# A change to a kernel

A Trainium2 kernel in raw Bass for eight cores. Each change is traced through the code before it is run; then its result is given, and at the end why.

## The inputs

From the reference program:

~~~python
D_MODEL = 1024
BATCH = 1
SEQ = 2048
DEPTH = 1
CONV_WIDTH = D_MODEL
CONV_K = 3
MLA_HEADS = 8
QK_NOPE = 128
QK_ROPE = 64
V_HEAD = 128
Q_LORA = 384
KV_LORA = 256
MLA_WIDTH = MLA_HEADS * V_HEAD
ROPE_THETA = 10000.0
Q_BLOCK = 128
EPS = 1e-6
_SEGMENTS = [CONV_WIDTH, CONV_WIDTH, CONV_WIDTH, CONV_WIDTH,
             Q_LORA, KV_LORA, QK_ROPE, MLA_WIDTH,
             D_MODEL, D_MODEL]
N_IN = int(sum(_SEGMENTS))
SPLIT_POINTS = [int(v) for v in np.cumsum(_SEGMENTS)[:-1]]
kernel_name = "hybrid_conv_mla_gated_merge"
_drawn_inputs = setup_inputs
def setup_inputs(seed: int = 0) -> dict:
    key = jax.random.key(seed)
    ks = jax.random.split(key, 20)
    f32 = jnp.float32
    def w(k, shape, fan_in):
        return jax.random.normal(k, shape, f32) * (fan_in ** -0.5)
    def gain(k, shape):
        return 1.0 + 0.01 * jax.random.normal(k, shape, f32)
    x = jax.random.normal(ks[0], (BATCH, SEQ, D_MODEL), f32)
    c = jax.random.normal(ks[1], (BATCH, D_MODEL), f32)
    positions = jnp.broadcast_to(jnp.arange(SEQ, dtype=jnp.int32)[None, :], (BATCH, SEQ))
    return {
        "x": x,
        "c": c,
        "positions": positions,
        "w_ada": w(ks[2], (DEPTH, D_MODEL, 3 * D_MODEL), D_MODEL) * 0.1,
        "b_ada": 0.01 * jax.random.normal(ks[3], (DEPTH, 3 * D_MODEL), f32),
        "g_pre": gain(ks[4], (DEPTH, D_MODEL)),
        "w_in": w(ks[5], (DEPTH, D_MODEL, N_IN), D_MODEL),
        "conv_w": w(ks[6], (DEPTH, CONV_K, CONV_WIDTH), CONV_K),
        "w_conv_out": w(ks[7], (DEPTH, CONV_WIDTH, D_MODEL), CONV_WIDTH),
        "g_q": gain(ks[8], (DEPTH, Q_LORA)),
        "w_uq": w(ks[9], (DEPTH, Q_LORA, MLA_HEADS * (QK_NOPE + QK_ROPE)), Q_LORA),
        "g_kv": gain(ks[10], (DEPTH, KV_LORA)),
        "w_ukv": w(ks[11], (DEPTH, KV_LORA, MLA_HEADS * (QK_NOPE + V_HEAD)), KV_LORA),
        "w_mla_out": w(ks[12], (DEPTH, MLA_WIDTH, D_MODEL), MLA_WIDTH),
        "w_out": w(ks[13], (DEPTH, D_MODEL, D_MODEL), D_MODEL),
        "g_post": gain(ks[14], (DEPTH, D_MODEL)),
    }
def setup_inputs(seed=0):
    import zlib
    import numpy as np
    out = dict(_drawn_inputs(seed))
    spreads = {}
    factors = {'b_ada': 5.474,
     'g_pre': 8.0,
     'g_q': 22.993,
     'w_uq': 6.15,
     'g_kv': 24.445,
     'w_ukv': 3.416,
     'w_mla_out': 3.444,
     'g_post': 64.0}
    for name, (base, spread) in spreads.items():
        noise = np.random.default_rng([zlib.crc32(name.encode()), seed]).standard_normal(out[name].shape)
        drawn = base * np.exp(spread * noise) if base else spread * noise
        out[name] = __import__('jax').numpy.asarray(drawn.astype(out[name].dtype))
    for name, factor in factors.items():
        out[name] = (out[name] * factor).astype(out[name].dtype)
    return out
~~~

## The kernel

This version passes the check below. Parts that the changes do not touch are left out, as marked.

~~~python
from contextlib import ExitStack
import numpy as np
import concourse.bass as bass
from concourse import mybir
CORES = 8
P = 128
SEQ, D = 2048, 1024
KD = D // P
SB = SEQ // P
RUN = P // CORES
OWN = SB * RUN
TB = OWN // P
CONV_K = 3
PAD = CONV_K - 1
HALO = SB * PAD
EXT = OWN + HALO
EXT_AT = [*range(0, EXT - P, P), EXT - P]
HEADS, NOPE, ROPE, VD = 8, 128, 64, 128
HALF = ROPE // 2
Q_LORA, KV_LORA = 384, 256
KQ, KL = Q_LORA // P, KV_LORA // P
KVW = KV_LORA + ROPE
EPS = 1e-6
ROPE_THETA = 10000.0
SCALE = float((NOPE + ROPE) ** -0.5)
MASKED = -3.0e38
CH = 512
# ... lines 28 to 31 left out
ACT = mybir.ActivationFunctionType
ALU = mybir.AluOpType
AX = mybir.AxisListType
C_BADA = 0
C_GPRE = C_BADA + 3 * KD
C_GQ = C_GPRE + KD
C_CONV = C_GQ + KQ
C_GPOST = C_CONV + CONV_K * KD
C_ROW = C_GPOST + KD
N_CST = C_ROW + 1
ROUND = 12582912.0
def _parts(x, bits, n):
    out = []
    for _ in range(n - 1):
        e = np.floor(np.log2(x))
        step = 2.0 ** (e - bits + 1)
        p = np.floor(x / step) * step
        out.append(float(p))
        x = x - p
    return out + [float(np.float32(x))]
TWO_PI = _parts(2.0 * np.pi, 8, 5)
TURN_STEPS = 2 + 2 * len(TWO_PI)
TAB_STEPS = 2 + 2 * TURN_STEPS + 1
TABLE = SB + TB
RAW = 4
RING, RING_F = 3, 5
RING_START = 6
START = RING + RING_START
AHEAD = 2
UNITS = []
TILES = []
FIRST = KQ + 4
H_GROUPS = [(0, 2), (2, 3), (3, 4), (4, 5), (5, 6), (6, 7), (7, 8)]
H_POOL = 7
BY_POOL = (2, 4)
START_LOW = {3: 0, 6: 1, 7: 2, 10: 3, 11: 4, 12: 5, 14: 6}
START_ROOT = 1
R_AT = 128
ADA_RAW = 7
START_LOADS = [("ada", 0), ("ada", 1), ("ada", 2), ("ada", 3), ("w1", 0), ("ada", 4), ("ada", 5), ("w1", 1), ("ada", 6),
               ("ada", 7), ("w1", 2), ("ada", 8), ("ada", 9), ("w1", 3), ("ada", 10), ("ada", 11), ("w1", 4), ("w1", 5),
               ("ada", 12), ("ada", 13), ("w1", 6), ("ada", 14), ("ada", 15), ("w1", 7), ("w1", 8)]
START_PRODUCTS = [(n, k) for n in range(3) for k in range(4)] + [(n, 4) for n in range(3)] + [(3, k) for k in range(5)] \
    + [(n, 5) for n in range(4)] + [(4, k) for k in range(6)] + [(5, k) for k in range(6)] + [(n, 6) for n in range(6)] \
    + [(6, k) for k in range(7)] + [(n, 7) for n in range(FIRST)]
EXTRA = {}
W_TILES = []
def _unit(kind, i, tile=None):
    if tile is not None and tile not in W_TILES:
        W_TILES.append(tile)
        TILES.append(tile)
    UNITS.append((kind, i, W_TILES.index(tile) if tile is not None else None))
def _plan():
    w1 = 0
    for j in range(KQ):
        _unit("qlat", j, ("w1", w1))
        w1 += 1
    for i in range(KD):
        for kind in "vcbz":
            _unit(kind, i, ("w1", w1))
            w1 += 1
            if (kind, i) == ("c", 1):
                _unit("qss", 0)
            if kind == "z" and i >= 1:
                TILES.append(("stat", 2 * (i - 1)))
                TILES.append(("stat", 2 * (i - 1) + 1))
    for kind in ("ga", "ya", "zz", "gb"):
        for j in range(KD):
            _unit(kind, j, ("w1", w1))
            w1 += 1
            if kind == "ga":
                TILES.append(("gate", j))
            if kind == "ya" and j < 2:
                TILES.append(("stat", SB - 2 + j))
            if kind == "ya" and j in (5, 6):
                _unit("gg", j - 5)
            if kind == "ga" and j in (1, 4, 7):
                _unit("kvb", j // 3)
    def keys(g):
        for a in (KL, *range(KL)):
            _unit("kt", (g, a))
    def queries(kind, half):
        for tb in range(TB):
            _unit(kind, (tb, half), ("qr", half) if kind == "qr" else None)
    for b in range(SB):
        _unit("kv", b, ("xt", b))
        if 4 <= b < SB - 1:
            EXTRA[len(UNITS) - 1] = [(b // 4 - 1, b % 4)]
        if b in (7, 11, 15):
            keys((b - 7) // 4)
        if b in (3, 7, 11, 15):
            for h in (b // 2 - 1, b // 2):
                _unit("q", h, ("uq", h // 2))
        if b in (6, 9):
            queries("qr", b // 8)
        if b in (8, 12):
            queries("qrt", b // 12)
    EXTRA[UNITS.index(("kv", SB - 1, W_TILES.index(("xt", SB - 1))))] = [(SB // 4 - 1, 0), (SB // 4 - 1, 1)]
    EXTRA[len(UNITS) - 1] = [(SB // 4 - 1, 2)]
    half = HEADS // 2
    for a, heads in ((0, range(half)), (0, range(half, HEADS)), (1, range(half, HEADS)), (1, range(half))):
        for h in heads:
            _unit("qt", (h, a), ("uk", h // 4))
        if (a, heads[0]) == (0, 0):
            keys(3)
_plan()
KW_BEHIND = [("w1", 20 + 4 * part) for part in range(KL + 1)]
LAST_GATE = [t for t in W_TILES if t[0] == "w1"][-1]
W_FINAL = len(W_TILES)
for _t in [("uv", i) for i in range(2)] + [("mo", i) for i in range(KD)] + [("wo", i) for i in range(KD)]:
    W_TILES.append(_t)
    TILES.append(_t)
UNIT_AT = {(kind, i): n for n, (kind, i, _) in enumerate(UNITS)}
TILE_AT = {t: s for s, t in enumerate(TILES)}
W_AT = {t: j for j, t in enumerate(W_TILES)}
LAST_USE = {}
for _n, (_, _, _j) in enumerate(UNITS):
    if _j is not None:
        LAST_USE[_j] = _n
N_UNITS = len(UNITS)
ROTARY = {}
for _kind, _i, _ in UNITS:
    if _kind == "qr":
        ROTARY[_i] = len(ROTARY)
def tile_width(t):
    kind = t[0]
    if kind in ("uq", "qr"):
        return 2 * Q_LORA
    return 1024
def latent_columns(i):
    n = ROPE if i == KL else P
    return slice(i * P, i * P + n), slice(i * D, i * D + KD * n), n
OL_PAIRS = [[], [0], [1], [2, 3]]
OL_EARLY = SB - 2
F_EARLY = 2
A_UNITS = [[0, 1, 2, 3], [4, 5], [6, 7]] + [[b] for b in range(8, SB)]
EXP_AHEAD = 2
CHUNKS, GROUPS = [], []
for _blocks in A_UNITS:
    _ch, _keys, _off = [], [], 0
    for _b in _blocks:
        for _c in range(_b // 4 + 1):
            _w = min(CH, (_b + 1) * P - _c * CH)
            _ch.append((_b, _c, len(_ch), _off + _c * CH, _w))
        _keys += [(_b, j, _off + j * P) for j in range(_b + 1)]
        _off += (_b + 1) * P
    CHUNKS.append(_ch)
    GROUPS.append([_keys[i:i + 4] for i in range(0, len(_keys), 4)])
CHUNK_N, BANK_USE = {}, {}
_uses = [0] * 4
# ... lines 182 to 186 left out
SCORE_USES = list(_uses)
SEGMENTS = {}
BLOCK_END = {}
# ... lines 190 to 195 left out
GROUP_N = {}
# ... lines 197 to 199 left out
GROUP_END = [max(s for (u, i, _), s in SEGMENTS.items() if GROUP_N[u, i] == n) for n in range(len(GROUP_N))]
def attention_steps():
    steps = [("scores", -1, i) for i in range(len(CHUNKS[0]))]
    late = []
    for u in range(len(A_UNITS)):
# ... lines 205 to 207 left out
        for i in range(max(len(GROUPS[u]) + 1, n_s)):
            if i < n_s:
                steps.append(("scores", u, i))
            if i < len(GROUPS[u]):
                steps.append(("turn", u, i))
# ... lines 213 to 221 left out
STEPS = attention_steps()
TURNS = {s[0:1] + s[1:]: n for n, s in enumerate(x for x in STEPS if x[0] in ("turn", "out"))}
P_LAST = {}
for _s, _n in TURNS.items():
    if _s[0] == "turn":
        P_LAST[_s[1]] = max(P_LAST.get(_s[1], 0), _n)
def build(nc, xo, xtok, pos, cst, crow, gkv, invf, hmask, wada, xall, xt, w1, kvw, uq, qr, uk, uv, mo, wo, out):
    with ExitStack() as ctx:
        sem = lambda name: ctx.enter_context(nc.semaphore(name))
        sems = lambda name, n: [sem(f"{name}{i}") for i in range(n)]
        psum = ctx.enter_context(nc.psum_tensor("psum", [P, 8, CH], F32))
        base = (nc.sbuf_base + 63) // 64 * 64
        def at(name, kib, shape, dt=F32):
            return nc.alloc_sbuf_tensor_at(name, [P] + list(shape), dt, offset=base + int(kib * 1024))
        ones = at("ones", 0, [P])
        ident = at("ident", 0.5, [P])
        ident_b = at("ident_b", 1, [P], BF16)
        mask_b = at("mask_b", 1.25, [P], BF16)
        consts = at("consts", 1.5, [N_CST])
        ada = at("ada", 1.8125, [3 * KD])
        a_col = at("a_col", 1.90625, [KD])
        g_col = at("g_col", 1.9375, [KD])
        scale_b = at("scale_b", 2.78125, [KD])
        x_ss = at("x_ss", 1.96875, [SB])
        r_tok = at("r_tok", 2.03125, [SB])
        st_t = at("st_t", 2.09375, [3, SB])
# ... lines 248 to 263 left out
        R = 13.5625
# ... lines 265 to 332 left out
        diag = at("diag", R + 76, [KD, P])
# ... lines 334 to 366 left out
        m_a_d = nc.dram_tensor("m_a_d", (P, KD, OWN), F32)
        zgate_d = nc.dram_tensor("zgate_d", (P, KD, OWN), F32)
        gate_b_d = nc.dram_tensor("gate_b_d", (P, KD, OWN), F32)
# ... lines 370 to 393 left out
        gate_done = sem("gate_done")
# ... lines 395 to 403 left out
        diag_ready = sem("diag_ready")
        stat_done = sem("stat_done")
        st_step = sem("st_step")
        st_root = sem("st_root")
# ... lines 408 to 460 left out
        def bank(n):
            return psum[:, n % 8, :]
        def wait_free(eng, n):
            eng.wait_ge(p_free[n % 8], n // 8 + 1)
        def free(ins, n):
            ins.then_inc(p_free[n % 8], 1)
        def unit(*key):
            return UNIT_AT[key]
        def w_split(j):
            if RING <= j < START:
                return start_hi[j - RING], start_lo[j - RING]
            if j < W_FINAL:
                slot = j if j < RING else (j - RING_START) % RING
                return w_hi[:, slot, :], w_lo[:, slot, :]
            f = j - W_FINAL
            return f_hi[:, f % RING_F, :], f_lo[:, f % RING_F, :]
# ... lines 477 to 491 left out
        def tile_in(eng, t):
            if t[0] == "ada":
                eng.wait_ge(ada_in[t[1] % ADA_RAW], 16 * (t[1] // ADA_RAW + 1))
                return ada_raw[t[1] % ADA_RAW][:]
            s = TILE_AT[t]
            eng.wait_ge(raw_in[s % RAW], 16 * (s // RAW + 1))
            return raw[:, s % RAW, 0:tile_width(t)]
        def stop_at(n):
            for m in range(n, -1, -1):
                if UNITS[m][2] is not None:
                    j = min(UNITS[m][2] + AHEAD, W_FINAL - 1)
                    if n < FIRST:
                        j = START + min(n, 1)
                    return TILE_AT[W_TILES[j]]
        ACT_UNITS = {}
        for n, (kind, i, _) in enumerate(UNITS):
# ... lines 508 to 510 left out
        def _(sp):
            def load_ada(i):
                if i >= ADA_RAW:
                    before = i - ADA_RAW
                    by_pool = sum(m <= before for m in BY_POOL)
                    if before in BY_POOL:
                        sp.wait_ge(prod_ready, by_pool)
                    else:
                        sp.wait_ge(ada_done, before + 1 - by_pool)
                sp.dma_start(ada_raw[i % ADA_RAW][:], wada[i]).then_inc(ada_in[i % ADA_RAW], 16)
            source = {"gate": wada, "stat": xall, "w1": w1, "xt": xt, "uq": uq, "qr": qr,
                      "uk": uk, "uv": uv, "mo": mo, "wo": wo}
            def load(s):
                kind, i = t = TILES[s]
                if s >= RAW:
                    before = TILES[s - RAW]
                    if before[0] == "gate":
                        sp.wait_ge(gate_done, before[1] + 1)
                    elif before[0] == "stat":
                        sp.wait_ge(stat_done, before[1] + 1)
                    else:
                        sp.wait_ge(wlo, W_AT[before] + 1)
                n = {"gate": 2 * KD + i}.get(kind, i)
                sp.dma_start(raw[:, s % RAW, 0:tile_width(t)], source[kind][n]).then_inc(raw_in[s % RAW], 16)
            sp.dma_start(consts[:], cst).then_inc(cst_in, 16)
            sp.dma_start(h_f[:], xo).then_inc(xo_in, 16)
            sp.dma_start(c_row[:], crow.to_broadcast([P, D])).then_inc(crow_in, 16)
# ... lines 538 to 546 left out
            for s, t in enumerate(TILES):
# ... lines 548 to 555 left out
                if t == LAST_GATE:
                    for j in range(KD):
                        wait_free(sp, unit("ya", j))
                        wait_free(sp, unit("zz", j))
                    sp.dma_start(m_a_d.ap(), m_a[:]).then_inc(ma_out, 16)
                    sp.dma_start(zgate_d.ap(), zgate[:]).then_inc(zg_out, 16)
                if t == ("xt", 4):
                    for j in range(KD):
                        wait_free(sp, unit("gb", j))
                    sp.dma_start(gate_b_d.ap(), gate_b[:]).then_inc(gb_out, 16)
                if t == ("mo", 0):
# ... lines 567 to 584 left out
        def subtract(eng, out_, x, hi):
            return eng.tensor_tensor(out_, x, hi.bitcast(F32), ALU.subtract)
        def latents(heads, late):
            blocks = slice(OL_EARLY, SB) if late else slice(0, OL_EARLY)
            cols = slice(blocks.start * RUN, blocks.stop * RUN)
            return (o_lat[:, :, heads, blocks].rearrange("p a h b r -> p a h (b r)"),
                    ol_hi[:, :, heads, cols], ol_lo[:, :, heads, cols])
        def latents_low(eng, heads, part, signal):
            x, hi, lo = latents(heads, part == HEADS // 2)
            eng.wait_ge(ol_hi_r, part + 1)
            subtract(eng, lo, x, hi).then_inc(signal, 1)
        def two_heads(pair):
            return slice(2 * pair, 2 * pair + 2)
        @blk.gpsimd
        def _(pool):
            pool.memset(ones[:], 1.0).then_inc(ready, 1)
            pool.memset(ident[:], 0.0).then_inc(ready, 1)
            pool.memset(ident_b[:], 0.0).then_inc(ready, 1)
            pool.wait_ge(ready, 3)
# ... lines 604 to 656 left out
            def product_of(m):
                x = tile_in(pool, ("ada", BY_POOL[m]))
                if m >= 1:
                    pool.wait_ge(ada_act, m)
                pool.tensor_tensor(product[:], x, c_row[:], ALU.mult).then_inc(prod_ready, 1)
            def h_low(k):
                pool.wait_ge(hhi_ready, k + 1)
                subtract(pool, h_lo[:, k, :], h_f[:, k, :], h_hi[:, k, :]).then_inc(hlo_p, 1)
# ... lines 665 to 676 left out
        def _(act):
# ... lines 678 to 682 left out
            def prepare(t):
                kind, i = t
                if kind == "stat":
                    x = tile_in(act, t)
                    if i >= 1:
                        act.wait_ge(stat_done, i)
                    act.activation(junk_a[:], x, ACT.Square, accum_out=x_ss[:, i:i + 1]).then_inc(stat_done, 1)
                elif t in W_AT:
                    j = W_AT[t]
                    x = tile_in(act, t)
                    w_buffer_free(act, j)
                    act.activation(w_split(j)[0][:, 0:tile_width(t)], x, ACT.Copy).then_inc(whi, 1)
            def product_sum(m):
                act.wait_ge(prod_ready, m + 1)
                column = BY_POOL[m] // 2 + KD * (BY_POOL[m] % 2)
                act.activation(product[:], product[:], ACT.Copy, accum_out=ada[:, column:column + 1]).then_inc(ada_act, 1)
            def h_block(k):
                g = [g for g, (first, end) in enumerate(H_GROUPS) if first <= k < end][0]
                act.wait_ge(col_step, 2 * g + 3)
                act.wait_ge(xr_ready, 1 + k // (KD // 2))
                for dst in (h_hi, h_f):
                    ins = act.activation(dst[:, k, :], h_f[:, k, :], ACT.Identity, bias=ada[:, k:k + 1],
                                         scale=a_col[:, k:k + 1])
                ins.then_inc(hhi_ready, 1)
            act.wait_ge(ro_step, 1)
            act.activation(r_o[:, 1, :], r_o[:, 0, :], ACT.Sqrt).then_inc(ro_root, 1)
            product_sum(0)
            prepare(W_TILES[0])
# ... lines 711 to 724 left out
            def y_high(i):
                act.wait_ge(y_ready, i + 1)
                act.activation(y_hi[:, i, :], y_t[:, i % 2, :], ACT.Copy).then_inc(yhi_r, 1)
            def key_extra(g, s):
                if s == 1:
                    act.wait_ge(lt_step, 5 * g + 1)
                    act.activation(kv_t[:, 1, 4 * g:4 * g + 4], kv_t[:, 0, 4 * g:4 * g + 4], ACT.Sqrt).then_inc(lt_root, 1)
                if s == 2:
                    four = slice(4 * (g % 2), 4 * (g % 2) + 4)
                    act.wait_ge(lat_n, 4 * g + 4)
                    act.activation(kn_hi[:, 4 * g:4 * g + 4, :], lat[:, four, 0:KV_LORA], ACT.Copy).then_inc(kn_hi_r, 1)
            place = START
            for n, (kind, i, _) in enumerate(UNITS):
                while place <= stop_at(n - 1 if n == unit("kv", SB - 1) else n):
                    prepare(TILES[place])
                    place += 1
                if kind == "qlat":
# ... lines 742 to 744 left out
                elif kind == "v":
                    if i == 2:
                        act.wait_ge(qs_step, 1)
                        act.activation(r_q[:, 1, :], r_q[:, 0, :], ACT.Sqrt).then_inc(qs_root, 1)
                    act.wait_ge(p_full, n + 1)
                    if i >= 2:
                        wait_free(act, unit("c", i - 2))
                    act.activation(v_t[:, i % 2, 0:OWN], bank(n)[:, 0:OWN], ACT.Copy).then_inc(u_act, 1)
                    if i == 3:
                        for k in range(KQ):
                            act.wait_ge(qn_f, k + 1)
                            act.activation(qn_hi[:, k, :], q_lat[:, k, :], ACT.Copy).then_inc(qn_hi_r, 1)
                elif kind == "c" and i == KD - 1:
                    act.wait_ge(tab_step, TAB_STEPS)
                    act.activation(s_half[:], ang[:], ACT.Sin, scale=0.5).then_inc(tab_sin, 1)
                    act.activation(sin_t[:], ang[:], ACT.Sin).then_inc(tab_sin, 1)
                elif kind == "b" and i >= 1:
                    y_high(i - 1)
                elif kind in ("z", "zz"):
                    act.wait_ge(p_full, n + 1)
                    if kind == "zz" and i < 2:
                        wait_free(act, unit("z", KD - 2 + i))
                    elif i >= 2:
                        wait_free(act, unit(kind, i - 2))
                    if kind == "z" and i >= 2:
                        act.wait_ge(y_ready, i - 1)
                    act.activation(sg_t[:, i % 2, :], bank(n)[:, 0:OWN], ACT.Sigmoid).then_inc(u_act, 1)
                elif kind in ("ga", "gb"):
                    if kind == "ga" and i == 2:
                        y_high(KD - 1)
                    act.wait_ge(p_full, n + 1)
                    dst = gate_a if kind == "ga" else gate_b
                    free(act.activation(dst[:, i, :], bank(n)[:, 0:OWN], ACT.Sigmoid), n)
                elif kind == "gg":
                    act.wait_ge(p_full, n + 1)
                    free(act.activation(gg[:, i * CH:(i + 1) * CH], bank(n), ACT.Copy), n)
                elif kind == "kvb":
                    cols, _, width = latent_columns(i)
                    act.wait_ge(p_full, n + 1)
                    free(act.activation(kv_bias[:, cols], bank(n)[:, 0:width], ACT.Copy), n)
                elif kind == "kv":
                    if i == 0:
                        act.wait_ge(st_step, 1)
                        act.activation(st_t[:, 1, :], st_t[:, 0, :], ACT.Sqrt).then_inc(st_root, 1)
                    wait_free(act, n)
                    if i >= 1:
                        act.wait_ge(lat_sq, i)
                    act.activation(junk_l[:], lat[:, i % 8, 0:KV_LORA], ACT.Square,
                                   accum_out=kv_ss[:, i:i + 1]).then_inc(lat_sq, 1)
                elif kind == "kt":
                    g, a = i
                    cols = slice(g * CH, (g + 1) * CH)
                    dst = kT_hi[:, a, cols] if a < KL else kr_hi[:, cols]
                    act.wait_ge(p_full, n + 1)
                    act.activation(dst, bank(n), ACT.Copy).then_inc(u_act, 1)
                elif kind == "q":
                    act.wait_ge(p_full, n + 1)
                    act.wait_ge(zg_out, 16)
                    act.wait_ge(ma_out, 16)
                    act.activation(qd_hi[:, i, :], bank(n)[:, 0:OWN], ACT.Copy).then_inc(u_act, 1)
                elif kind == "qrt":
                    tb, half = i
                    act.wait_ge(p_full, n + 1)
                    act.wait_ge(gb_out, 16)
                    dst = qr_s[:, 8 * tb:8 * tb + 8, 4 * half:4 * half + 4, :].rearrange("p b h r -> p h b r")
                    src = bank(n).rearrange("p (h b r) -> p h b r", h=4, b=8)
                    for h in range(4):
                        ins = act.activation(dst[:, h], src[:, h], ACT.Copy)
                    ins.then_inc(u_act, 1)
                elif kind == "qt":
# ... lines 815 to 818 left out
                    act.activation(qt_hi[:, a, :, h, :], bank(n)[:, 0:OWN].rearrange("p (b r) -> p b r", r=RUN),
                                   ACT.Copy).then_inc(u_act, 1)
                if n - 2 >= 0 and UNITS[n - 2][0] == "kvb":
                    part = UNITS[n - 2][1]
                    cols, part_i, _ = latent_columns(part)
# ... lines 824 to 828 left out
            def exponentials(u, first, end):
                for b, c, s_bank, off, w in CHUNKS[u][first:end]:
                    if c == 0:
                        act.wait_ge(nm_ready, b + 1)
                    if off == 0 and u >= 2:
                        act.wait_ge(t_full, P_LAST[u - 2] + 1)
                    act.activation(probs[:, u % 2, off:off + w], psum[:, s_bank, 0:w], ACT.Exp,
                                   bias=neg_max[:, b:b + 1], scale=SCALE,
                                   accum_out=row_sum[:, b, c:c + 1]).then_inc(s_free[s_bank], 1)
# ... lines 838 to 885 left out
            for tb in range(TB):
# ... lines 887 to 892 left out
                act.wait_ge(o_step, 6 * tb + 2)
                act.activation(o_t[:, tb, 1:2], o_t[:, tb, 0:1], ACT.Sqrt).then_inc(o_root, 1)
        @blk.vector
        def _(dve):
            def newton(r, root, mean, step, done):
                dve.reciprocal(r, root).then_inc(step, 1)
                dve.wait_ge(step, done + 1)
                dve.scalar_tensor_tensor(out=root, in0=r, scalar=-0.5, in1=r, op0=ALU.mult, op1=ALU.mult).then_inc(step, 1)
                dve.wait_ge(step, done + 2)
                dve.tensor_tensor(root, root, mean, ALU.mult).then_inc(step, 1)
                dve.wait_ge(step, done + 3)
                dve.scalar_tensor_tensor(out=r, in0=root, scalar=1.5, in1=r, op0=ALU.add, op1=ALU.mult).then_inc(step, 1)
                dve.wait_ge(step, done + 4)
            dve.wait_ge(ready, 6)
            dve.wait_ge(cst_in, 16)
            dve.tensor_scalar(mask_b[:], iota_f[:], consts[:, C_ROW:C_ROW + 1], MASKED, ALU.is_gt, ALU.mult).then_inc(ready, 1)
            def modulation(t, column, done):
                x = tile_in(dve, t)
                if done >= 1:
                    dve.wait_ge(ada_done if t[0] == "ada" else gate_done, done)
                dve.scalar_tensor_tensor(out=junk[:], in0=x, scalar=1.0, in1=c_row[:], op0=ALU.mult, op1=ALU.mult,
                                         accum_out=ada[:, column:column + 1])\
                   .then_inc(ada_done if t[0] == "ada" else gate_done, 1)
            def prepare(t):
                kind, i = t
                if kind == "gate":
                    modulation(t, 2 * KD + i, i)
                elif t in W_AT:
                    j = W_AT[t]
                    cols = slice(0, tile_width(t))
                    hi, lo = w_split(j)
                    dve.wait_ge(whi, j + 1)
                    subtract(dve, lo[:, cols], raw[:, TILE_AT[t] % RAW, cols], hi[:, cols]).then_inc(wlo, 1)
            dve.tensor_scalar(scale_b[:], consts[:, C_BADA + KD:C_BADA + 2 * KD], 1.0, None, ALU.add).then_inc(col_step, 1)
            dve.wait_ge(col_step, 1)
            summed = [0]
            for half in range(2):
                dve.wait_ge(sq_ready, half + 1)
                dve.tensor_reduce(sq_sum[:, half, :],
                                  squares[:, half * KD // 2:(half + 1) * KD // 2, :].rearrange("p k n -> p n k"),
                                  AX.X, ALU.add).then_inc(sqs_ready, 1)
            dve.wait_ge(sqs_ready, 2)
            dve.tensor_tensor(sq_sum[:, 0, :], sq_sum[:, 0, :], sq_sum[:, 1, :], ALU.add).then_inc(sqs_ready, 1)
            def h_columns(g):
                first, end = H_GROUPS[g]
                last = 2 * end - 1
                dve.wait_ge(ada_done, last + 1 - sum(i <= last for i in BY_POOL))
                if sum(i <= last for i in BY_POOL):
                    dve.wait_ge(ada_act, sum(i <= last for i in BY_POOL))
                m = slice(first, end)
                dve.tensor_tensor(ada[:, m], ada[:, m], consts[:, C_BADA + first:C_BADA + end], ALU.add)
                dve.tensor_tensor(a_col[:, m], ada[:, KD + first:KD + end], scale_b[:, m], ALU.add).then_inc(col_step, 1)
                dve.wait_ge(col_step, 2 * g + 2)
                dve.tensor_tensor(a_col[:, m], a_col[:, m], consts[:, C_GPRE + first:C_GPRE + end], ALU.mult).then_inc(col_step, 1)
            def normed(half):
                dve.wait_ge(rb_ready, 1)
                rows = slice(half * KD // 2, (half + 1) * KD // 2)
                dve.tensor_tensor(h_f[:, rows, :], h_f[:, rows, :],
                                  psum[:, 7, R_AT:R_AT + EXT].unsqueeze(1).to_broadcast([P, KD // 2, EXT]),
                                  ALU.mult).then_inc(xr_ready, 1)
            def h_low(m):
                dve.wait_ge(hhi_ready, m + 1)
                subtract(dve, h_lo[:, m, :], h_f[:, m, :], h_hi[:, m, :]).then_inc(hlo_d, 1)
            dve.wait_ge(crow_in, 16)
            for i in range(2 * KD):
                if i not in BY_POOL:
                    modulation(("ada", i), i // 2 + KD * (i % 2), summed[0])
                    summed[0] += 1
                if i == 0:
                    dve.wait_ge(ss_ready, 1)
                    dve.tensor_scalar(r_o[:, 0, :], psum[:, 7, 0:len(EXT_AT)], 1.0 / D, EPS, ALU.mult, ALU.add).then_inc(ro_step, 1)
                    dve.wait_ge(ro_root, 1)
                    newton(r_o[:, 2, :], r_o[:, 1, :], r_o[:, 0, :], ro_step, 1)
                    for b in range(len(EXT_AT)):
                        ins = dve.tensor_scalar(r_diag[:, b, :], ident[:], r_o[:, 2, b:b + 1], None, ALU.mult)
                    ins.then_inc(ro_step, 1)
                if i == START_ROOT:
                    normed(0)
                for g in range(len(H_GROUPS)):
                    if i == 2 * H_GROUPS[g][1] - (2 if 2 * H_GROUPS[g][1] - 1 in BY_POOL else 1):
                        h_columns(g)
                if i == KD - 1:
                    normed(1)
                if i in START_LOW:
                    prepare(W_TILES[START_LOW[i]])
            h_low(KD - 1)
            for j in range(FIRST, START):
                prepare(W_TILES[j])
            def y_low(i):
                dve.wait_ge(yhi_r, i + 1)
                subtract(dve, y_lo[:, i, :], y_t[:, i % 2, :], y_hi[:, i, :]).then_inc(ylo_r, 1)
            def key_extra(g, s):
                blocks = slice(4 * g, 4 * g + 4)
                four = slice(4 * (g % 2), 4 * (g % 2) + 4)
                if s == 0:
                    dve.wait_ge(lat_sq, 4 * g + 4)
                    dve.tensor_scalar(kv_t[:, 0, blocks], kv_ss[:, blocks], 1.0 / KV_LORA, EPS, ALU.mult, ALU.add).then_inc(lt_step, 1)
                if s == 1:
                    dve.wait_ge(lt_root, g + 1)
                    newton(kv_t[:, 2, blocks], kv_t[:, 1, blocks], kv_t[:, 0, blocks], lt_step, 5 * g + 1)
                    for b in range(4):
                        x = lat[:, 4 * (g % 2) + b, 0:KV_LORA]
                        dve.scalar_tensor_tensor(out=x, in0=x, scalar=kv_t[:, 2, 4 * g + b:4 * g + b + 1],
                                                 in1=gkv_row[:], op0=ALU.mult, op1=ALU.mult).then_inc(lat_n, 1)
                if s == (3 if g < SB // 4 - 2 else 2):
                    dve.wait_ge(kn_hi_r, g + 1)
                    subtract(dve, kn_lo[:, 4 * g:4 * g + 4, :], lat[:, four, 0:KV_LORA],
                             kn_hi[:, 4 * g:4 * g + 4, :]).then_inc(kn_lo_r, 1)
            place = START
            for n, (kind, i, _) in enumerate(UNITS):
                while place <= stop_at(n - 1 if n == unit("kv", SB - 1) else n):
                    prepare(TILES[place])
                    place += 1
                x = bank(n)[:, 0:OWN]
                if kind == "v":
                    if i == 6:
                        for k in range(KD):
                            ins = dve.tensor_scalar(b_bc[:, k, :], ones[:], ada[:, k:k + 1], None, ALU.mult)
                        ins.then_inc(bb_ready, 1)
                    if i == 2:
                        dve.wait_ge(qs_root, 1)
                        newton(q_sq[:, 0, :], r_q[:, 1, :], r_q[:, 0, :], qs_step, 1)
                        for k in range(KQ):
                            dve.scalar_tensor_tensor(out=q_lat[:, k, :], in0=q_lat[:, k, :],
                                                     scalar=consts[:, C_GQ + k:C_GQ + k + 1], in1=q_sq[:, 0, :],
                                                     op0=ALU.mult, op1=ALU.mult).then_inc(qn_f, 1)
                    if i == 4:
# ... lines 1020 to 1026 left out
                elif kind == "c":
# ... lines 1028 to 1037 left out
                    for tap in range(CONV_K):
                        col = C_CONV + tap * KD + i
                        w_tap, u = consts[:, col:col + 1], u_t[:, i % 2, :, tap:tap + RUN]
                        if tap == 0:
                            dve.tensor_scalar(cv, u, w_tap, None, ALU.mult).then_inc(cv_step, 1)
                        else:
                            dve.wait_ge(cv_step, 3 * i + tap)
                            dve.scalar_tensor_tensor(out=cv, in0=u, scalar=w_tap, in1=cv, op0=ALU.mult,
                                                     op1=ALU.add).then_inc(cv_step, 1)
                elif kind == "b":
                    dve.wait_ge(p_full, n + 1)
                    dve.wait_ge(cv_step, 3 * i + 3)
                    free(dve.tensor_tensor(cv_t[:, i % 2, :], x, cv_t[:, i % 2, :], ALU.mult), n)
                    if i >= 1:
                        y_low(i - 1)
                elif kind == "z":
                    dve.wait_ge(u_act, ACT_UNITS[n])
                    if i >= 2:
                        dve.wait_ge(ylo_r, i - 1)
                    free(dve.tensor_tensor(y_t[:, i % 2, :], x, sg_t[:, i % 2, :], ALU.mult), n)
                    wait_free(dve, n)
                    wait_free(dve, unit("b", i))
                    dve.tensor_tensor(y_t[:, i % 2, :], y_t[:, i % 2, :], cv_t[:, i % 2, :], ALU.mult).then_inc(y_ready, 1)
                    if i == KD - 1:
                        dve.wait_ge(y_ready, KD)
                elif kind == "ga" and i == 3:
                    y_low(KD - 1)
                elif kind == "ga" and i == 1:
                    dve.wait_ge(tab_sin, 2)
                    dve.scalar_tensor_tensor(out=cos_t[:], in0=s_half[:], scalar=-2.0, in1=s_half[:],
                                             op0=ALU.mult, op1=ALU.mult).then_inc(tab_sin, 1)
                    dve.wait_ge(tab_sin, 3)
                    dve.tensor_scalar(cos_t[:], cos_t[:], 1.0, None, ALU.add).then_inc(tab_sin, 1)
                    dve.wait_ge(tab_sin, 4)
                elif kind == "ya":
                    if i == 3:
                        dve.wait_ge(gate_done, KD)
                        dve.tensor_tensor(g_col[:], ada[:, 2 * KD:], consts[:, C_BADA + 2 * KD:C_BADA + 3 * KD],
                                          ALU.add).then_inc(diag_ready, 1)
                        dve.wait_ge(diag_ready, 1)
                        dve.tensor_tensor(g_col[:], g_col[:], consts[:, C_GPOST:C_GPOST + KD], ALU.mult).then_inc(diag_ready, 1)
                        dve.wait_ge(diag_ready, 2)
                        for k in range(KD):
                            ins = dve.tensor_scalar(diag[:, k, :], ident[:], g_col[:, k:k + 1], None, ALU.mult)
                        ins.then_inc(diag_ready, 1)
                    dve.wait_ge(p_full, n + 1)
                    wait_free(dve, unit("ga", i))
                    free(dve.tensor_tensor(m_a[:, i, :], x, gate_a[:, i, :], ALU.mult), n)
                elif kind == "zz":
                    dve.wait_ge(u_act, ACT_UNITS[n])
                    free(dve.tensor_tensor(zgate[:, i, :], x, sg_t[:, i % 2, :], ALU.mult), n)
                elif kind == "kvb":
                    _, part_i, width = latent_columns(i)
                    dve.wait_ge(p_full, n + 1)
                    for k in range(KD):
                        cols = kw_raw[:, part_i][:, k * width:(k + 1) * width]
                        ins = dve.tensor_scalar(cols, cols, a_col[:, k:k + 1], None, ALU.mult)
                    ins.then_inc(kw_scaled, 1)
                elif kind == "gb" and i == 6:
                    dve.wait_ge(stat_done, SB)
                    dve.tensor_scalar(st_t[:, 0, :], x_ss[:], 1.0 / D, EPS, ALU.mult, ALU.add).then_inc(st_step, 1)
                elif kind == "qss":
                    dve.wait_ge(p_full, n + 1)
                    free(dve.tensor_scalar(r_q[:, 0, :], x, 1.0 / Q_LORA, EPS, ALU.mult, ALU.add), n)
                    wait_free(dve, n)
                    dve.sem_inc(qs_step, 1)
                elif kind == "kv":
                    if i == 0:
                        dve.wait_ge(st_root, 1)
                        newton(r_tok[:], st_t[:, 1, :], st_t[:, 0, :], st_step, 1)
                        for j in range(KL + 1):
                            wait_free(dve, unit("kvb", j))
                        wait_free(dve, unit("zz", KD - 1))
                    if i >= 8 and i % 4 == 0:
                        dve.wait_ge(kn_lo_r, i // 4 - 1)
                        dve.wait_ge(kr_step, i // 4 - 1)
                    dve.wait_ge(p_full, n + 1)
                    free(dve.scalar_tensor_tensor(out=lat[:, i % 8, :], in0=bank(n)[:, 0:KVW], scalar=r_tok[:, i:i + 1],
                                                  in1=kv_bias[:], op0=ALU.mult, op1=ALU.add), n)
                elif kind == "kt":
                    g, a = i
                    cols = slice(g * CH, (g + 1) * CH)
                    hi, lo = (kT_hi[:, a, cols], kT_lo[:, a, cols]) if a < KL else (kr_hi[:, cols], kr_lo[:, cols])
                    dve.wait_ge(u_act, ACT_UNITS[n])
                    free(subtract(dve, lo, bank(n), hi), n)
                elif kind == "q":
                    dve.wait_ge(u_act, ACT_UNITS[n])
                    free(subtract(dve, qd_lo[:, i, :], x, qd_hi[:, i, :]), n)
                elif kind == "qr":
                    tb, half = i
                    q1 = x.rearrange("p (h d) -> p h d", h=4)[:, :, 0:HALF]
                    q2 = x.rearrange("p (h d) -> p h d", h=4)[:, :, HALF:ROPE]
                    c, s_ = (t[:, SB + tb, :].unsqueeze(1).to_broadcast([P, 4, HALF]) for t in (cos_t, sin_t))
                    dve.wait_ge(p_full, n + 1)
# ... lines 1132 to 1139 left out
                    for d in range(2):
                        dve.tensor_tensor(q_rope[tb][:, :, d * ROPE:d * ROPE + HALF], rt[:, 0], rt[:, 1], ALU.subtract)
                        ins = dve.tensor_tensor(q_rope[tb][:, :, d * ROPE + HALF:(d + 1) * ROPE], rt[:, 2], rt[:, 3], ALU.add)
                    ins.then_inc(rotated, 1)
                elif kind == "qrt":
                    tb, half = i
                    dve.wait_ge(u_act, ACT_UNITS[n])
                    rows = slice(ROPE, P)
                    src = bank(n).rearrange("p (h b r) -> p h b r", h=4, b=8)
                    dst = qr_s[:, 8 * tb:8 * tb + 8, 4 * half:4 * half + 4, :].rearrange("p b h r -> p h b r")
                    for h in range(4):
                        ins = subtract(dve, dst[rows, h], src[rows, h], dst[rows, h])
                    free(ins, n)
                elif kind == "qt":
# ... lines 1154 to 1159 left out
                    free(subtract(dve, qt_lo[:, a, :, h, :], x.rearrange("p (b r) -> p b r", r=RUN), qt_hi[:, a, :, h, :]), n)
                if n >= 3 and UNITS[n - 3][0] == "kvb":
                    part_n = UNITS[n - 3][1]
                    cols, part_i, _ = latent_columns(part_n)
# ... lines 1164 to 1169 left out
            def row_maximum(u, i):
# ... lines 1171 to 1178 left out
                if c > 0:
# ... lines 1180 to 1182 left out
                    dve.wait_ge(mx_step, maxima[0])
                dve.tensor_scalar(neg_max[:, b:b + 1], most, -SCALE, None, ALU.mult).then_inc(nm_ready, 1)
            def normalise(b):
                for c in range(b // 4 + 1):
                    s_bank, use = BANK_USE[b, c]
                    dve.wait_ge(s_free[s_bank], use + 1)
                dve.tensor_reduce(total[:, b:b + 1], row_sum[:, b, 0:b // 4 + 1], AX.X, ALU.add).then_inc(iv_step, 1)
                dve.wait_ge(iv_step, 2 * b + 1)
                dve.reciprocal(inverse[:, b:b + 1], total[:, b:b + 1]).then_inc(iv_step, 1)
                dve.wait_ge(iv_step, 2 * b + 2)
                dve.wait_ge(pv_done, BLOCK_END[b] + 1)
                if b >= 4:
                    dve.wait_ge(t_full, [k for s, k in TURNS.items() if s[0] == "out" and s[2] == b - 4][0] + 1)
                dve.tensor_scalar(o_n[:, b % 4, :], psum[:, 6 + b % 2, 0:KV_LORA], inverse[:, b:b + 1], None,
                                  ALU.mult).then_inc(acc_free, 1)
# ... lines 1198 to 1212 left out
            def gated_low(h):
                dve.wait_ge(og_hi_r, h + 1)
                subtract(dve, o_lo[:, h, :], o_g[:, h, :], o_hi[:, h, :]).then_inc(og_lo_r, 1)
            def gated(h):
                dve.wait_ge(f_full, h + 1)
                if h == 0:
                    dve.wait_ge(zg_in, 16)
                dve.tensor_tensor(o_g[:, h, :], psum[:, h % 4, 0:OWN], zgate2[:, h, :], ALU.mult).then_inc(f_free[h % 4], 1)
# ... lines 1221 to 1232 left out
            def merged_low(n):
                dve.wait_ge(m_hi_r, n + 1)
                subtract(dve, m_lo[:, n, :], m_a2[:, n, :], m_hi[:, n, :]).then_inc(m_lo_r, 1)
            for n in range(KD):
# ... lines 1237 to 1242 left out
                dve.wait_ge(f_free[4 + n % 4], n // 4 + 1)
                dve.tensor_tensor(m_a2[:, n, :], m_a2[:, n, :], e_t[:, n, :], ALU.add).then_inc(m_ready, 1)
                if n >= 1:
                    merged_low(n - 1)
# ... lines 1247 to 1250 left out
            for tb in range(TB):
                st = lambda n: o_t[:, tb, n:n + 1]
                def gained(f):
                    half = slice(f * CH, (f + 1) * CH)
                    dve.wait_ge(o_sq_r, 2 * tb + f + 1)
                    dve.tensor_tensor(o_fin[:, tb, half], psum[:, 2 * tb + f, :], gg[:, half], ALU.mult).then_inc(o_gained, 1)
                dve.wait_ge(o_sq_r, 2 * tb + 1)
                dve.tensor_scalar(st(0), o_ss[:, tb, 0:1], 1.0 / D, EPS, ALU.mult, ALU.add).then_inc(o_step, 1)
                gained(0)
                dve.wait_ge(o_sq_r, 2 * tb + 2)
                dve.wait_ge(o_step, 6 * tb + 1)
                dve.scalar_tensor_tensor(out=st(0), in0=o_ss[:, tb, 1:2], scalar=1.0 / D, in1=st(0), op0=ALU.mult,
                                         op1=ALU.add).then_inc(o_step, 1)
                gained(1)
                dve.wait_ge(o_root, tb + 1)
                newton(st(2), st(1), st(0), o_step, 6 * tb + 2)
                dve.wait_ge(o_gained, 2 * tb + 2)
                for f in range(2):
                    half = slice(f * CH, (f + 1) * CH)
                    dve.scalar_tensor_tensor(out=o_fin[:, tb, half], in0=o_fin[:, tb, half], scalar=st(2),
                                             in1=x_own[:, tb, half], op0=ALU.mult, op1=ALU.add).then_inc(o_done, 1)
        @blk.tensor
        def _(pe):
            def passes(out_, a, b, start, stop):
                pe.matmul(out_, a[0], b[1], start=start, stop=False)
                pe.matmul(out_, a[1], b[0], start=False, stop=False)
                return pe.matmul(out_, a[0], b[0], start=False, stop=stop)
# ... lines 1278 to 1289 left out
            def split_ready(j):
                pe.wait_ge(wlo, j + 1)
            def columns(pair, k, n=P):
                return tuple(x[:, k * n:(k + 1) * n] for x in pair)
# ... lines 1294 to 1305 left out
            for n, (kind, i, j) in enumerate(UNITS):
# ... lines 1307 to 1328 left out
                elif kind == "gg":
                    pe.wait_ge(diag_ready, 3)
                    for k in range(4):
                        ins = pe.matmul(o[:, k * P:(k + 1) * P], ones[:], diag[:, 4 * i + k, :], start=True, stop=True,
# ... lines 1333 to 1471 left out
def kernel(x, c, positions, w_ada, b_ada, g_pre, w_in, conv_w, w_conv_out, g_q, w_uq, g_kv, w_ukv,
# ... lines 1473 to 1477 left out
    def cols(v, n):
        return _np.ascontiguousarray(v.reshape(n, P).T)
    def tiles(w):
        k, n = w.shape
        return w.reshape(k // P, P, n // P, P).transpose(2, 1, 0, 3).reshape(n // P, P, k)
# ... lines 1483 to 1534 left out
    for name, a in maps[0].items():
        args[name] = nc.dram_tensor(f"in_{name}", a.shape, _mybir.dt.from_np(a.dtype), kind="ExternalInput").ap()
    out = nc.dram_tensor("out", (TB, P, D), F32, kind="ExternalOutput").ap()
# ... lines 1538 to 1542 left out
~~~

## The check

Each version is built for the chip and then run in the instruction-level simulator with its race detector on. The run must end, and the outputs must be finite and agree with the reference within bounds. A version can fail by a data race, a semaphore race, a deadlock, NaN or inf, wrong values, a read of memory that it has not written, or a refusal by the build. The simulator fills memory that was never written with NaN and refuses most reads of bytes that still belong to an earlier tile.

## Change 1, to the kernel above

~~~diff
--- before.py
+++ after.py
@@ -81,6 +81,7 @@
         W_TILES.append(tile)
         TILES.append(tile)
     UNITS.append((kind, i, W_TILES.index(tile) if tile is not None else None))
+SPREAD = [("gate", _n) for _n in range(KD)] + [("stat", _n) for _n in range(KD, 3 * SB // 4)]
 def _plan():
     w1 = 0
     for j in range(KQ):
@@ -93,17 +94,16 @@
             if (kind, i) == ("c", 1):
                 _unit("qss", 0)
             if kind == "z" and i >= 1:
-                TILES.append(("stat", 2 * (i - 1)))
-                TILES.append(("stat", 2 * (i - 1) + 1))
+                TILES.append(("stat", i - (i < KD - 1)))
+            if (kind, i) == ("b", KD - 1):
+                TILES.append(("stat", KD - 2))
     for kind in ("ga", "ya", "zz", "gb"):
         for j in range(KD):
             _unit(kind, j, ("w1", w1))
             w1 += 1
-            if kind == "ga":
-                TILES.append(("gate", j))
-            if kind == "ya" and j < 2:
-                TILES.append(("stat", SB - 2 + j))
-            if kind == "ya" and j in (5, 6):
+            if j in (1, 4, 7):
+                TILES.append(SPREAD.pop(0))
+            if kind == "gb" and j in (5, 6):
                 _unit("gg", j - 5)
             if kind == "ga" and j in (1, 4, 7):
                 _unit("kvb", j // 3)
@@ -115,6 +115,8 @@
             _unit(kind, (tb, half), ("qr", half) if kind == "qr" else None)
     for b in range(SB):
         _unit("kv", b, ("xt", b))
+        if b < SB // 4:
+            TILES.append(("stat", 3 * SB // 4 + b))
         if 4 <= b < SB - 1:
             EXTRA[len(UNITS) - 1] = [(b // 4 - 1, b % 4)]
         if b in (7, 11, 15):
@@ -149,6 +151,7 @@
     if _j is not None:
         LAST_USE[_j] = _n
 N_UNITS = len(UNITS)
+STAT_ROWS = [slice(0, 3 * SB // 4), slice(3 * SB // 4, SB)]
 ROTARY = {}
 for _kind, _i, _ in UNITS:
     if _kind == "qr":
@@ -783,9 +786,11 @@
                     act.wait_ge(p_full, n + 1)
                     free(act.activation(kv_bias[:, cols], bank(n)[:, 0:width], ACT.Copy), n)
                 elif kind == "kv":
-                    if i == 0:
-                        act.wait_ge(st_step, 1)
-                        act.activation(st_t[:, 1, :], st_t[:, 0, :], ACT.Sqrt).then_inc(st_root, 1)
+                    if i in (0, 11):
+                        g = i // 11
+                        rows = STAT_ROWS[g]
+                        act.wait_ge(st_step, 5 * g + 1)
+                        act.activation(st_t[:, 1, rows], st_t[:, 0, rows], ACT.Sqrt).then_inc(st_root, 1)
                     wait_free(act, n)
                     if i >= 1:
                         act.wait_ge(lat_sq, i)
@@ -981,6 +986,10 @@
             def y_low(i):
                 dve.wait_ge(yhi_r, i + 1)
                 subtract(dve, y_lo[:, i, :], y_t[:, i % 2, :], y_hi[:, i, :]).then_inc(ylo_r, 1)
+            def row_means(g):
+                rows = STAT_ROWS[g]
+                dve.wait_ge(stat_done, rows.stop)
+                dve.tensor_scalar(st_t[:, 0, rows], x_ss[:, rows], 1.0 / D, EPS, ALU.mult, ALU.add).then_inc(st_step, 1)
             def key_extra(g, s):
                 blocks = slice(4 * g, 4 * g + 4)
                 four = slice(4 * (g % 2), 4 * (g % 2) + 4)
@@ -1069,17 +1078,17 @@
                     dve.wait_ge(tab_sin, 3)
                     dve.tensor_scalar(cos_t[:], cos_t[:], 1.0, None, ALU.add).then_inc(tab_sin, 1)
                     dve.wait_ge(tab_sin, 4)
+                elif kind == "gb" and i == 3:
+                    dve.wait_ge(gate_done, KD)
+                    dve.tensor_tensor(g_col[:], ada[:, 2 * KD:], consts[:, C_BADA + 2 * KD:C_BADA + 3 * KD],
+                                      ALU.add).then_inc(diag_ready, 1)
+                    dve.wait_ge(diag_ready, 1)
+                    dve.tensor_tensor(g_col[:], g_col[:], consts[:, C_GPOST:C_GPOST + KD], ALU.mult).then_inc(diag_ready, 1)
+                    dve.wait_ge(diag_ready, 2)
+                    for k in range(KD):
+                        ins = dve.tensor_scalar(diag[:, k, :], ident[:], g_col[:, k:k + 1], None, ALU.mult)
+                    ins.then_inc(diag_ready, 1)
                 elif kind == "ya":
-                    if i == 3:
-                        dve.wait_ge(gate_done, KD)
-                        dve.tensor_tensor(g_col[:], ada[:, 2 * KD:], consts[:, C_BADA + 2 * KD:C_BADA + 3 * KD],
-                                          ALU.add).then_inc(diag_ready, 1)
-                        dve.wait_ge(diag_ready, 1)
-                        dve.tensor_tensor(g_col[:], g_col[:], consts[:, C_GPOST:C_GPOST + KD], ALU.mult).then_inc(diag_ready, 1)
-                        dve.wait_ge(diag_ready, 2)
-                        for k in range(KD):
-                            ins = dve.tensor_scalar(diag[:, k, :], ident[:], g_col[:, k:k + 1], None, ALU.mult)
-                        ins.then_inc(diag_ready, 1)
                     dve.wait_ge(p_full, n + 1)
                     wait_free(dve, unit("ga", i))
                     free(dve.tensor_tensor(m_a[:, i, :], x, gate_a[:, i, :], ALU.mult), n)
@@ -1094,17 +1103,21 @@
                         ins = dve.tensor_scalar(cols, cols, a_col[:, k:k + 1], None, ALU.mult)
                     ins.then_inc(kw_scaled, 1)
                 elif kind == "gb" and i == 6:
-                    dve.wait_ge(stat_done, SB)
-                    dve.tensor_scalar(st_t[:, 0, :], x_ss[:], 1.0 / D, EPS, ALU.mult, ALU.add).then_inc(st_step, 1)
+                    row_means(0)
                 elif kind == "qss":
                     dve.wait_ge(p_full, n + 1)
                     free(dve.tensor_scalar(r_q[:, 0, :], x, 1.0 / Q_LORA, EPS, ALU.mult, ALU.add), n)
                     wait_free(dve, n)
                     dve.sem_inc(qs_step, 1)
                 elif kind == "kv":
+                    if i == 10:
+                        row_means(1)
+                    if i in (0, 12):
+                        g = i // 12
+                        rows = STAT_ROWS[g]
+                        dve.wait_ge(st_root, g + 1)
+                        newton(r_tok[:, rows], st_t[:, 1, rows], st_t[:, 0, rows], st_step, 5 * g + 1)
                     if i == 0:
-                        dve.wait_ge(st_root, 1)
-                        newton(r_tok[:], st_t[:, 1, :], st_t[:, 0, :], st_step, 1)
                         for j in range(KL + 1):
                             wait_free(dve, unit("kvb", j))
                         wait_free(dve, unit("zz", KD - 1))
~~~

### Trace

1. The hunks in order.
 - `SPREAD` is new: gates 0–7, then stats 8–11.
 - `_plan` places stats 0–7 among the `z` units. It pops `SPREAD` at j in (1, 4, 7) of `ga`, `ya`, `zz`, `gb`, and appends stats 12–15 after `kv` 0–3. The `gg` units move from `ya` 5, 6 to `gb` 5, 6.
 - `STAT_ROWS` is new: columns 0:12 and 12:16 of `x_ss`, `st_t`, `r_tok`.
 - ScalarE's square root becomes two, at `kv` 0 and 11 (`st_step`, `st_root`).
 - VectorE gains `row_means(g)`, which waits on `stat_done`.
 - The `g_col` and `diag` block moves from `ya` 3 to `gb` 3 (`diag_ready`).
 - `row_means(0)` runs at `gb` 6 and `row_means(1)` at `kv` 10. The `newton` calls run at `kv` 0 and 12.

2. Is the stat order still the one that the counters assume? ScalarE waits `stat_done >= i` before tile i, and the loader waits `before[1] + 1`, so indices must rise along `TILES`.
 - `i - (i < KD - 1)` gives 0 at z1, 1 at z2, and 5 at z6. For i = 7 the `b` line appends stat 6 first, and z7 then gives 7.
 - The pops number 4·3 = 12, and `SPREAD` has 8 + (12 − 8) = 12 entries, so none runs empty and none remains. `ga` takes gates 0–2, `ya` takes 3–5, `zz` takes 6, 7 and stat 8, and `gb` takes 9, 10, 11. The `kv` units give 12–15.
 - Every index 0–15 and every gate 0–7 occurs once, in order.

3. Does the raw ring of four slots still recycle safely? Near the end the order is gb4, stat10, gb5, gb6, gb7, stat11, xt0, stat12, xt1, stat13, xt2, stat14, xt3, stat15, xt4.
 - The load of stat11 finds stat10 four places back and waits `stat_done >= 11`.
 - stat13 finds stat11 and waits 12. xt2 finds xt0 and waits on `wlo`. xt4 finds xt2.
 - A weight tile is freed by VectorE's low part, which waits for ScalarE's high part through `whi`, so both readers are over. A gate is freed by `gate_done` and a stat by `stat_done`. The slots are guarded for all three kinds.

4. Can the loader block something that it is itself waiting for?
 - At `LAST_GATE` (gb7's tile) it waits for all `ya` and `zz` units. Unit zz7 prepares only as far as gb1, which is loaded earlier.
 - At `("xt", 4)` it waits for all `gb` units. Unit gb7 prepares as far as xt1, passing stat11, xt0 and stat12, and all of these precede xt4.
 - No cycle appears. Lines 548–555 and 567–584 of the loader are left out.

5. Are the gates done where they are now summed? VectorE at `gb` 3 waits `gate_done >= 8`. Gate 7 sits after zz4's tile. `stop_at` at `gb` 3 reaches gb5's tile, and VectorE's own `prepare` loop runs before the branch. All eight `modulation` calls therefore precede this wait on the same queue. The accumulator columns are covered by the wait, as the Trainium skill's page on VectorE requires: its drain does not make a same-engine read after write safe.

6. Does `gg` still see a complete `diag`? TensorE waits `diag_ready >= 3` at gg0, after gb5. The increments are two for `g_col` and one on the eighth `diag` write, all at `gb` 3 on VectorE. That point needs nothing from gg0 or later, so no cycle forms. ScalarE's `gg` branch waits `p_full` and frees its own bank, one release per unit.

7. What of the bank numbers, which shift by two between the old and new places of `gg`? `bank(n)` and `wait_free` both compute from the same n. Just before `kv` 0 the units are gb2, gb3, gb4, gb5, gg0, gb6, gg1, gb7, so kv0 reuses gb2's bank, which ScalarE frees. The totals before `kv` and after are unchanged. The `kvb` follow-ups at n − 2 and n − 3 lie in `ga`/`ya` 0–2, ahead of the old `gg` place, so they keep their neighbours.

8. Can the later reads of `diag` meet an overwrite at `kv` 0? VectorE's first `lat` write comes after `p_full` of kv0. The Trainium skill's TensorE page states that matmuls start and complete in program order, so gg0 and gg1 have finished reading by then. Whether any buffer that aliases `diag` at `R + 76` is written between `ya` and `gb` 6 cannot be seen, because the allocations in lines 265–332 and 334–366 are left out. The same holds for the now longer lives of `c_row`, `junk` and `junk_a`. The destination `gg` already had to survive from `ya` 5 to the end, so writing it later displaces nothing that was there before.

9. Does `row_means(0)` wait for something that its own unit holds back? It needs `stat_done >= 12`. At `gb` 6, `stop_at` is xt0's tile, since gb6 + 2 is xt0. ScalarE takes stat11 and then xt0 there, before its unit work.
 - VectorE also prepares xt0 first, waiting on `whi`. That high part needs a ring slot last used by gb5, whose matmuls come before gg0 and need only earlier banks. The body of `w_buffer_free` is partly left out.
 - ScalarE reaches stat11 without needing VectorE's `gb` 6 branch. The wait is met.

10. The counts of `st_step` run as follows: `row_means(0)` 1; `newton` with done = 1 goes through 2, 3, 4, 5; `row_means(1)` 6; `newton` with done = 6 goes through 7, 8, 9, 10.
 - ScalarE waits 1 at `kv` 0 and 5·1 + 1 = 6 at `kv` 11, with 11 // 11 = 1. VectorE waits `st_root` 1, then 2 with 12 // 12 = 1.
 - All `st_step` increments are VectorE's in chain order, and both `st_root` increments are ScalarE's. No foreign increment can satisfy a wait early.

11. Is the second half ready in time? `row_means(1)` waits 16. stat15 precedes xt4, which ScalarE prepares by `kv` 2, well before `kv` 10. VectorE at `kv` 10 depends on no root, ScalarE at `kv` 11 depends on `kv` 10, and VectorE at `kv` 12 depends on `kv` 11.
 - `r_tok` columns 0–11 serve `kv` 0–11 after the first `newton`, and columns 12–15 are written just before `kv` 12 reads its column. The final wait in `newton` covers that read.
 - While `row_means(0)` reads `x_ss` 0:12, ScalarE writes only columns from 12 on. The `st_t` slices of the two groups are disjoint.

12. Are the new operands legal? They are fp32 SBUF slices of width 12 or 4 on all 128 partitions, with the same operations as before and a free-axis range only. Memory does not grow.

13. Weighing: no ordering, count or deadlock fault survives in the printed code. The riskiest new access is `kv` 12's read of `r_tok`, closed by `dve.wait_ge(st_root, g + 1)` and the `newton` chain. The remaining risk is aliasing of `diag`, `c_row` or `junk_a` in unprinted allocations. The forecast is a pass.

Verdict before the run: it passes the check (chance of passing: 80 in 100).

### Result

The version passed the check. It also gave the right result on a Trainium2 chip.

## Why change 1 passed

A near version deadlocked:

~~~text
DeadlockException: Deadlock detected!
simulate(): machine quiescent with 43 timeline(s) still parked — deadlock:
  core 0 I-2098: parked on SemWait { wait: SyncWait { sync_type: semaphore, id: 147, ant_name: Some("whi"), wait_mode: sem_ge_imm, wait_value: Some(35), wait_reg: None }, receive_overhead_ns: 7 }
  core 0 I-307: parked on SemWait { wait: SyncWait { sync_type: semaphore, id: 144, ant_name: Some("stat_done"), wait_mode: sem_ge_imm, wait_value: Some(8), wait_reg: None }, receive_overhead_ns: 0 }
[cut]
~~~

From that version to this one:

~~~diff
--- before.py
+++ after.py
@@ -95,7 +95,7 @@
                 _unit("qss", 0)
             if kind == "z" and i >= 1:
-                TILES.append(("stat", i - 1))
+                TILES.append(("stat", i - (i < KD - 1)))
             if (kind, i) == ("b", KD - 1):
-                TILES.append(("stat", KD - 1))
+                TILES.append(("stat", KD - 2))
     for kind in ("ga", "ya", "zz", "gb"):
         for j in range(KD):
~~~

The change is most easily broken by the order in which the `stat` tiles enter `TILES`. ScalarE's `prepare` runs `act.wait_ge(stat_done, i)` before tile i, and each tile adds one count, so tile 7 can start only after tile 6. ScalarE takes `TILES` in order. The rule, which comes from the code, is that indices must rise along `TILES`.

Here `TILES.append(("stat", KD - 2))` after `("b", KD - 1)` adds stat 6. The `z` line gives 5 at z6 and 7 at z7, so the order is stat 5, the tiles of v7, c7 and b7, stat 6, z7's tile, stat 7.

The near version put `("stat", KD - 1)`, stat 7, after b7, and `i - 1`, stat 6, after z7. ScalarE reached stat 7 with `stat_done` at 6 and needed 7, while stat 6 lay behind it.

ScalarE's own wait is not among the printed lines, but both printed waits fit. `whi` 35 is W tile 34, which is z7's tile (`KQ` plus 31): likely VectorE, since ScalarE never got past stat 7. `stat_done` 8 is likely the loader: ga1's tile comes four places after stat 7 and waits `before[1] + 1`.

The other moved pieces keep rising counts too: stats 8–11 from `SPREAD`, 12–15 among the `kv` units, with `row_means` waiting on `rows.stop`. The kernel before the change emitted `2 * (i - 1)` and its successor, which also rise.

The trace in hindsight. Step 2 decided it: it named `stat_done >= i`, concluded that indices must rise along `TILES`, and recounted stat 6 after b7 and stat 7 after z7. Steps 3 and 11 each hold a false detail. `_plan` gives the `q` units after `kv` 3 the tile `("uq", 0)`, so uq0 stands between stat15 and xt4. Step 3 leaves it out: uq0 finds xt2 four places back, while xt4 finds stat14 and waits `stat_done >= 15`. Step 11 has ScalarE prepare xt4 by `kv` 2, where `stop_at` reaches only uq0; xt4 comes at `kv` 3. Both conclusions stand, since `stat_done` guards a stat slot and stat15 precedes uq0. Other counts of the trace hold when recomputed: 12 pops, `stop_at` at `gb` 6 reaching xt0, `st_step` 1 to 10.

Step 8 left open the aliasing of `diag`, `c_row` and `junk_a` in unprinted allocations, and step 9 rested partly on `w_buffer_free`, whose body is left out whole rather than partly as that step says. The simulator pass with its race detector, and the correct chip result, show no harm there in the runs made.

To carry over. When tiles move within a shared load order and a consumer waits on a cumulative count by tile index, write out the emitted order at the irregular spots and check that each index follows its predecessor.
